# A change to a kernel

A Trainium2 kernel in Tile. Each change is traced through the code before it is run; then its result is given, and at the end why.

## The inputs

From the reference program:

~~~python
D_MODEL = 1024
BATCH = 1
SEQ = 1024
DEPTH = 1
DEC_BATCH = 8
DEC_SEQ = 16
PAST_LEN = 1024
CHUNK = 64
N_PAST_CHUNKS = 8
BAND = (N_PAST_CHUNKS + 1) * CHUNK
HEAD_DIM = 64
ATT_W = D_MODEL // 2
N_HEADS = ATT_W // HEAD_DIM
CONV_CH = D_MODEL - ATT_W
N_CONV_GROUPS = CONV_CH // HEAD_DIM
MIX_W = ATT_W + CONV_CH
PROJ_W = 3 * ATT_W + 3 * CONV_CH
CONV_W = 3
REL_CLIP = 128
D_FF = ((8 * D_MODEL // 3 + 127) // 128) * 128
EPS = 1e-6
NEG_INF = -1e30
SCALE = HEAD_DIM ** -0.5
kernel_name = "hybrid_streaming_encoder_step"
_first_inputs = setup_inputs
_narrow_inputs = setup_inputs
~~~

The reference program's inputs, by name, type and shape:

~~~text
x_prompt: float32 [1, 1024, 1024]
x_sample: float32 [8, 16, 1024]
cache_attn_k: float32 [1, 8, 512, 8, 64]
cache_attn_v: float32 [1, 8, 512, 8, 64]
state_mix_conv: float32 [1, 8, 2, 512]
state_ffn_conv: float32 [1, 8, 2, 5632]
ln1: float32 [1, 1024]
w_in: float32 [1, 1024, 3072]
rel_table: float32 [1, 8, 257]
conv_w: float32 [1, 3, 512]
attn_g: float32 [1, 512]
conv_g: float32 [1, 512]
w_out: float32 [1, 1024, 1024]
ln2: float32 [1, 1024]
w_up: float32 [1, 1024, 5632]
fconv_w: float32 [1, 3, 5632]
fconv_b: float32 [1, 5632]
w_down: float32 [1, 2816, 1024]
final_norm: float32 [1024]
~~~

## The kernel

This version passes the check below. Lines that stand in the diff are not repeated here, as marked.

~~~python
# ... lines 1 to 3 stand in the diff
import concourse.tile as tile
from concourse import mybir
from concourse._compat import with_exitstack
F32 = mybir.dt.float32
R32 = mybir.dt.float32r
AF = mybir.ActivationFunctionType
ALU = mybir.AluOpType
P = 128
D = 1024
KT = 8
NB = 3
BT = 384
TOK = 1152
SEQ = 1024
NS = 8
TS = 16
NF = 22
PAIRS = 4
PAST = 512
NK = PAST + TS
EXT = 2 + SEQ + NS * (TS + 2)
# ... lines 25 to 31 stand in the diff
    smp = t[:, 2 + SEQ :].rearrange("p (s w) -> p s w", w=TS + 2)
    return [((0, 256), t[:, 2 + 768 : 2 + SEQ]), ((256, 384), smp[:, :, 2 : TS + 2])]
def conv_parts(t, b):
    if b < 2:
        return [((0, BT), t[:, b * BT : (b + 1) * BT])]
    smp = t[:, 2 + SEQ : 2 + SEQ + NS * (TS + 2)].rearrange("p (s w) -> p s w", w=TS + 2)
    return [((0, 256), t[:, 768:SEQ]), ((256, 384), smp[:, :, 0:TS])]
def like(ap, ref):
    if len(ref.shape) == 3:
        return ap.rearrange("p (s t) -> p s t", t=TS)
    return ap
@with_exitstack
def body(ctx: ExitStack, tc: tile.TileContext, A: dict):
    nc = tc.nc
    PSUM = bass.MemoryType.PSUM
# ... lines 47 to 53 stand in the diff
    cst = cp.tile([P, C_END], F32, name="cst")
    vecs = cp.tile([P, 36], F32, name="vecs")
    cw = cp.tile([P, 4, 3], F32, name="cw")
    chist = cp.tile([P, 4, NS, 2], F32, name="chist")
    cpst = cp.tile([P, 4, 2], F32, name="cpst")
    fw = cp.tile([P, 2 * NF, 4], F32, name="fw")
    RB = cp.tile([P, TOK], F32, name="RB")
# ... lines 61 to 67 stand in the diff
    smask = cst[:, C_SM : C_SM + 4]
    ln1, ln2, fing = vecs[:, 0:8], vecs[:, 8:16], vecs[:, 16:24]
    again, cgain = vecs[:, 24:28], vecs[:, 28:32]
    def bank(name):
        return pa.tile([P, 512], F32, tag="a", name=name)
    def load_w(src, wh=None, wl=None):
        wr = wp.tile([P, 1024], F32, tag="wr", name="wr")
        sync.dma_start(wr, src)
        if wh is None:
            wh = wp.tile([P, 1024], R32, tag="wh", name="wh")
            wl = wp.tile([P, 1024], R32, tag="wl", name="wl")
        act.activation(wh, wr, AF.Copy)
        vec.tensor_tensor(wl, wr, wh.bitcast(F32), ALU.subtract)
        return wh, wl
    def mm3(ps, lh, ll, rh, rl, start, stop):
        pe.matmul(ps, lh, rh, start=start, stop=False)
        pe.matmul(ps, lh, rl, start=False, stop=False)
        pe.matmul(ps, ll, rh, start=False, stop=stop)
    def unit(w, H, L, b, order=range(KT)):
        wh, wl = w
        ps = bank("pu")[:, :BT]
        for n, k in enumerate(order):
            ks = slice(k * P, (k + 1) * P)
            bs = slice(b * BT, (b + 1) * BT)
# ... lines 92 to 155 stand in the diff
                sq = small("gsq")
                act.activation(sq, src[:, b * BT : (b + 1) * BT], AF.Square)
                pe.matmul(st[32 * b : 32 * b + 32, :BT], ind, sq, start=True, stop=True)
            ve = small("gve")
# ... lines 160 to 167 stand in the diff
                ex = bank("pe")[:, :BT]
                rs = slice(32 * b, 32 * b + 32)
                pe.matmul(ex, selr[rs], yh[rs], start=True, stop=False)
# ... lines 171 to 223 stand in the diff
            sync.dma_start(bt, A["tab"][h])
            pool.memset(bt[0:64, 576:640], NEG)
            pool.memset(bt[64:128, 0:64], NEG)
            return bt
        def softmax(S, bias, n, halves):
            SC = p2.tile([P, 640], F32, tag="P", name="SC", bufs=5)
            nm = p2.tile([P, 1], F32, tag="nm", name="nm", bufs=4)
            l = p2.tile([P, 1], F32, tag="l", name="l", bufs=4)
            if halves:
                m = n // 2
                src = S.rearrange("p (a c) -> p a c", a=2)[:, :, :m]
                dst = SC[:, :n].rearrange("p (a c) -> p a c", a=2)
                bias = bias.rearrange("p (a c) -> p a c", a=2)
            else:
                src, dst = S[:, :n], SC[:, :n]
            vec.tensor_tensor_reduce(
                out=dst, in0=src, in1=bias, scale=-1.0, scalar=3e38, op0=ALU.add, op1=ALU.min, accum_out=nm
            )
# ... lines 242 to 252 stand in the diff
                ks = slice(kt0 * P + off, kt0 * P + off + w)
                pe.matmul(S[:, dst : dst + w], q, KH[:, ks], start=True, stop=False)
# ... lines 255 to 281 stand in the diff
                for s in range(2):
                    sync.dma_start(kc[:, s, :PAST], A["kc"][g, 4 * j + 2 * q + s])
                    t0 = (4 * j + 2 * q + s) * TS
                    pool.tensor_copy(kc[:, s, PAST:], NKt[:, g, t0 : t0 + TS])
                vc = p2.tile([P, 2, 4, P], F32, tag="k4", name="VC", bufs=6)
                for s in range(2):
                    sync.dma_start(vc[:, s], A["vc"][g, 4 * j + 2 * q + s])
                KC.append(kc)
                VC.append(vc)
            qb = QB[j]
            for hd in range(2):
                rs = slice(64 * hd, 64 * hd + 64)
                pool.tensor_copy(
# ... lines 295 to 301 stand in the diff
                        S[32 * s : 32 * s + 32, 512 * hf : 512 * hf + 264],
                        qb[:, s],
                        KC[s // 2][:, s % 2, 264 * hf : 264 * hf + 264],
                        start=True,
# ... lines 306 to 319 stand in the diff
                for s in range(4):
                    pe.matmul(
                        O[32 * s : 32 * s + 32, :P],
                        PT[:, c * P + 32 * s : c * P + 32 * s + 32],
                        VC[s // 2][:, s % 2, c],
                        start=c == 0,
                        stop=False,
                    )
            pe.matmul(O[:, :P], PT[:, 512:640], VS[:, g * P : (g + 1) * P], start=False, stop=True)
            om = p2.tile([P, P], F32, tag="om", name="om")
            vec.scalar_tensor_tensor(om, O[:, :P], l, hmask, ALU.mult, ALU.mult)
# ... lines 331 to 336 stand in the diff
            for b in range(NB):
# ... lines 338 to 343 stand in the diff
            smp = ext[:, 2 + SEQ :].rearrange("p (s w) -> p s w", w=TS + 2)
            pool.tensor_copy(smp[:, :, 0:2], chist[:, j])
            for b in range(NB):
                ps = unit(wu, xh, xl, b)
                bs = slice(b * BT, (b + 1) * BT)
                hu = small("hu")
# ... lines 350 to 355 stand in the diff
            act.activation(cv[:, :CV], ext[:, 0:CV], AF.Copy, scale=cw[:, j, 0:1])
# ... lines 357 to 385 stand in the diff
                for hd in range(2):
# ... lines 387 to 399 stand in the diff
    def bank(name):
        flip[0] ^= 1
        return (pa if flip[0] else pb).tile([P, 512], F32, tag="a", name=name)
# ... lines 403 to 418 stand in the diff
        return ML[k // 4][:, k % 4]
    def h2h(k):
        return H2H[k // 4][:, k % 4]
    def h2l(k):
        return H2L[k // 4][:, k % 4]
    sqa = big3("sqa")
    for c in range(KT):
        w = load_w(A["wout"][c])
        x2 = big3("x2")
        sync.dma_start(x2[:, :TOK].rearrange("p (b t) -> p b t", b=NB), A["x"][:, :, c].rearrange("b p t -> p b t"))
        for b in range(NB):
            ps = unit(w, mh, ml, b)
            bs = slice(b * BT, (b + 1) * BT)
            vec.tensor_tensor(x2[:, bs], ps, x2[:, bs], ALU.add)
        pool.dma_start(x2d[c], x2[:, :TOK])
        act.activation(h2h(c), x2[:, :TOK], AF.Copy, scale=ln2[:, c : c + 1])
        vec.scalar_tensor_tensor(
            h2l(c), x2[:, :TOK], ln2[:, c : c + 1], h2h(c).bitcast(F32), ALU.mult, ALU.subtract
        )
        if c == 0:
            act.activation(sqa[:, :TOK], x2[:, :TOK], AF.Square)
        else:
# ... lines 441 to 461 stand in the diff
    fhist = p3.tile([P, 2 * NF, NS, 2], F32, tag="fhist", name="fhist")
    fpst = p3.tile([P, 2 * NF, 2], F32, tag="fpst", name="fpst")
    sync.dma_start(fhist, A["fhist"])
    U0, U1 = (hp.tile([P, 4 * TOK], R32, tag="H", name=f"U{i}") for i in range(2))
    AHL = [u.rearrange("p (a t) -> p a t", a=2) for u in (U0[:, : 2 * TOK], U0[:, 2 * TOK :], U1[:, : 2 * TOK])]
    W1 = p3.tile([P, 2048], R32, name="W1")
    WD = [(u[:, o : o + 1024], u[:, o + 1024 : o + 2048]) for u, o in ((U1, 2 * TOK), (W1, 0))]
    def up_tile(n):
        w = load_w(A["wup"][n])
        ext = big3("fe")
        pool.memset(ext[:, 0:2], 0.0)
        smp = ext[:, 2 + SEQ :].rearrange("p (s w) -> p s w", w=TS + 2)
        pool.tensor_copy(smp[:, :, 0:2], fhist[:, n])
        for b in range(NB):
            ps = unit(w, h2h, h2l, b)
            for (lo, hi), dst in ext_parts(ext, b):
                vec.tensor_tensor(dst, like(ps[:, lo:hi], dst), like(RB[:, b * BT + lo : b * BT + hi], dst), ALU.mult)
        pool.tensor_copy(fpst[:, n], ext[:, SEQ : SEQ + 2])
        pool.tensor_copy(fhist[:, n], smp[:, :, TS : TS + 2])
        cv = big3("fc")
        act.activation(cv[:, :CV], ext[:, 0:CV], AF.Identity, scale=fw[:, n, 0:1], bias=fw[:, n, 3:4])
        for i in (1, 2):
            vec.scalar_tensor_tensor(cv[:, :CV], ext[:, i : i + CV], fw[:, n, i : i + 1], cv[:, :CV], ALU.mult, ALU.add)
        return cv
    def act_tile(f, dst):
        ga = up_tile(f)
        act.activation(ga[:, :CV], ga[:, :CV], AF.Silu)
        va = up_tile(NF + f)
        m = va
        vec.tensor_tensor(m[:, :SEQ], ga[:, :SEQ], va[:, :SEQ], ALU.mult)
        gs, vs = (
            t[:, 2 + SEQ : 2 + SEQ + NS * (TS + 2)].rearrange("p (s w) -> p s w", w=TS + 2)[:, :, 0:TS] for t in (ga, va)
        )
        ms = ga[:, 0:P]
        vec.tensor_tensor(ms.rearrange("p (s t) -> p s t", t=TS), gs, vs, ALU.mult)
        for src, o, n in ((m, 0, SEQ), (ms, SEQ, P)):
            act.activation(dst[:, 0, o : o + n], src[:, :n], AF.Copy)
            vec.tensor_tensor(dst[:, 1, o : o + n], src[:, :n], dst[:, 0, o : o + n].bitcast(F32), ALU.subtract)
    def down(fs, dst, wd, border=False):
        units = [(c, b) for c in range(KT) for b in range(NB)]
        if border:
            units = [(c, b) for b in range(NB) for c in range(KT)]
        for c, b in units:
            ps = bank("pd")[:, :BT]
            bs = slice(b * BT, (b + 1) * BT)
            for n, (a, w) in enumerate(zip(dst, wd)):
                cs = slice(c * P, (c + 1) * P)
                mm3(ps, w[0][:, cs], w[1][:, cs], a[:, 0, bs], a[:, 1, bs], n == 0, n == len(dst) - 1)
            av = ACC[c // 4][:, c % 4, bs]
            vec.tensor_tensor(av, ps, av, ALU.add)
    prev = None
    for ch in range(NF // 2):
        fs = (2 * ch, 2 * ch + 1)
        dst = [AHL[f % 3] for f in fs]
        for n, f in enumerate(fs):
            act_tile(f, dst[n])
            if n == 0 and prev is not None:
# ... lines 519 to 546 stand in the diff
    i = {k: np.asarray(v) for k, v in inputs.items()}
    f32 = np.float32
    xs = np.concatenate([i["x_prompt"][0], i["x_sample"].reshape(NS * TS, D)], axis=0)
    cols = np.concatenate([np.arange(0, 1024), np.arange(1536, 3072)])
    def col_tiles(w):
        return w.reshape(KT, P, -1, P).transpose(2, 1, 0, 3).reshape(-1, P, KT * P)
# ... lines 553 to 559 stand in the diff
        cst[32 * b, C_SEL : C_SEL + 64] = 1.0
        cst[32 * b + 16, C_SEL + 64 : C_SEL + P] = 1.0
    cst[:, C_HM : C_HM + P] = (r[:, None] // 16 % 2) == (r[None, :] // 64)
    cst[:, C_ST : C_ST + 64] = (r[:, None] // 32 * 16 + r[:, None] % 16) == np.arange(64)[None, :]
    cst[:, C_SM : C_SM + 4] = (r[:, None] // 32) == np.arange(4)[None, :]
    def feat(v):
        return v.reshape(-1, P).T
    vecs = np.concatenate(
        [feat(i["ln1"]), feat(i["ln2"]), feat(i["final_norm"]), feat(i["attn_g"]), feat(i["conv_g"]), np.zeros((P, 4), f32)],
        axis=1,
    )
    tab = i["rel_table"][0]
    tab = tab[:, np.minimum(P + PAST + r[:, None] - np.arange(640)[None, :], 2 * P)]
    wv = i["w_in"][0][:, 1024:1536].reshape(2, 4, P, 2, 256).transpose(3, 0, 2, 1, 4).reshape(2, 2, P, 1024)
    kc = i["cache_attn_k"][0].reshape(NS, PAST, PAIRS, P).transpose(2, 0, 3, 1)
    vc = i["cache_attn_v"][0].reshape(NS, 4, P, PAIRS, P).transpose(3, 0, 2, 1, 4)
    ins = {
        "x": xs.reshape(NB, BT, KT, P).transpose(0, 3, 2, 1),
        "win": col_tiles(i["w_in"][0][:, cols]),
        "wv": wv,
        "wout": col_tiles(i["w_out"][0]),
        "wup": col_tiles(i["w_up"][0]),
        "wdn": i["w_down"][0].reshape(NF, P, D),
        "kc": kc,
        "vc": vc,
        "chist": i["state_mix_conv"][0].reshape(NS, 2, 4, P).transpose(3, 2, 0, 1),
        "fhist": i["state_ffn_conv"][0].reshape(NS, 2, 2 * NF, P).transpose(3, 2, 0, 1),
        "vecs": vecs,
        "cw": i["conv_w"][0].reshape(3, 4, P).transpose(2, 1, 0),
        "fw": np.concatenate([i["fconv_w"][0], i["fconv_b"]], axis=0).reshape(4, 2 * NF, P).transpose(2, 1, 0),
        "tab": tab,
        "cst": cst,
    }
    outs = {
        "y": (NB, P, KT, BT),
        "kout": (PAIRS, P, 640),
        "vout": (P, 5, 512),
        "cpout": (P, 4, 2),
        "csout": (P, 4, NS, 2),
        "fpout": (P, 2 * NF, 2),
        "fsout": (P, 2 * NF, NS, 2),
    }
    ins = {k: np.ascontiguousarray(v) for k, v in ins.items()}
    nc = bacc.Bacc("TRN2", target_bir_lowering=False, num_devices=1)
    A = {}
    for k, v in ins.items():
        A[k] = nc.dram_tensor("in_" + k, v.shape, mybir.dt.from_np(v.dtype), kind="ExternalInput").ap()
    for k, s in outs.items():
        A[k] = nc.dram_tensor("out_" + k, s, F32, kind="ExternalOutput").ap()
    with tile.TileContext(nc) as tc:
        body(tc, A)
    res = run_bass_kernel_spmd(nc, [{"in_" + k: v for k, v in ins.items()}], core_ids=[0]).results[0]
    o = {k: np.asarray(res["out_" + k]) for k in outs}
    y = o["y"].transpose(0, 3, 2, 1).reshape(TOK, D)
    kk = o["kout"].transpose(2, 0, 1).reshape(640, 8, 64)
    vv = o["vout"].transpose(1, 0, 2).reshape(640, 8, 64)
    cs = o["csout"].transpose(2, 3, 1, 0).reshape(NS, 2, 512)
    fs = o["fsout"].transpose(2, 3, 1, 0).reshape(NS, 2, 2 * NF * P)
    c = np.ascontiguousarray
    return (
        c(y[:SEQ][None]),
        c(y[SEQ:].reshape(NS, TS, D)),
        c(kk[None, None, :512]),
        c(vv[None, None, :512]),
        c(o["cpout"].transpose(2, 1, 0).reshape(1, 1, 2, 512)),
        c(o["fpout"].transpose(2, 1, 0).reshape(1, 1, 2, 2 * NF * P)),
        c(kk[512:].reshape(1, NS, TS, 8, 64)),
        c(vv[512:].reshape(1, NS, TS, 8, 64)),
        c(cs[None]),
        c(fs[None]),
    )
~~~

## The check

Each version is built for the chip and then run in the instruction-level simulator with its race detector on. The run must end, and the outputs must be finite and agree with the reference within bounds. A version can fail by a data race, a semaphore race, a deadlock, NaN or inf, wrong values, a read of memory that it has not written, or a refusal by the build. The simulator fills memory that was never written with NaN and refuses most reads of bytes that still belong to an earlier tile. Tile gives a tile its slot at its first write; tiles of one tag take their slots in the order in which the code first writes them, while other ready work may be reordered; a deadlock over slots is found when the kernel is built.

## Change 1, to the kernel above

~~~diff
--- before.py
+++ after.py
@@ -1,3 +1,4 @@
+from collections import deque
 from contextlib import ExitStack
 import numpy as np
 import concourse.bass as bass
@@ -25,7 +26,7 @@
 CV = EXT - 2
 EPS = 1e-6
 NEG = -1e30
-C_ID, C_ONE, C_IND, C_SEL, C_HM, C_ST, C_SM, C_END = 0, 128, 256, 288, 416, 544, 608, 612
+C_ID, C_ONE, C_IND, C_SEL, C_HM, C_ST, C_SM, C_SC, C_END = 0, 128, 129, 161, 289, 417, 481, 485, 486
 def ext_parts(t, b):
     if b < 2:
         return [((0, BT), t[:, 2 + b * BT : 2 + (b + 1) * BT])]
@@ -47,7 +48,7 @@
     act, vec, pool, pe, sync = nc.scalar, nc.vector, nc.gpsimd, nc.tensor, nc.sync
     cp = ctx.enter_context(tc.tile_pool(name="cp", bufs=1))
     wp = ctx.enter_context(tc.tile_pool(name="wp", bufs=2))
-    hp = ctx.enter_context(tc.tile_pool(name="hp", bufs=6))
+    hp = ctx.enter_context(tc.tile_pool(name="hp", bufs=5))
     pa = ctx.enter_context(tc.tile_pool(name="pa", bufs=4, space=PSUM))
     dp = ctx.enter_context(tc.tile_pool(name="dp", bufs=1, space=bass.MemoryType.DRAM))
     x2d = [dp.tile([P, TOK], F32, name=f"x2d{c}", tag=f"x2d{c}") for c in range(KT)]
@@ -61,7 +62,8 @@
     RT = cp.tile([P, 9], F32, name="RT")
     selr = cp.tile([P, P], R32, name="selr")
     ident = cst[:, C_ID : C_ID + P]
-    ones = cst[:, C_ONE : C_ONE + P]
+    selc = cst[:, C_SC : C_SC + 1]
+    allone = cp.tile([P, P], F32, name="allone")
     ind = cst[:, C_IND : C_IND + 32]
     hmask = cst[:, C_HM : C_HM + P]
     selt = cst[:, C_ST : C_ST + 64]
@@ -92,64 +94,72 @@
             mm3(ps, wh[:, ks], wl[:, ks], H(k)[:, bs], L(k)[:, bs], n == 0, n == KT - 1)
         return ps
     def rsqrt(tp, ve, out, npart=P, tag="h", width=BT, bufs=4):
-        r = tp.tile([P, width], F32, tag=tag, name="rsr", bufs=bufs)[:npart]
-        t = tp.tile([P, width], F32, tag=tag, name="rst", bufs=bufs)[:npart]
+        r = tp.tile([P, width], F32, tag=tag, name="rsr", bufs=bufs)[:npart, : ve.shape[1]]
+        t = tp.tile([P, width], F32, tag=tag, name="rst", bufs=bufs)[:npart, : ve.shape[1]]
         act.activation(r, ve, AF.Sqrt)
         vec.reciprocal(r, r)
         vec.tensor_tensor(t, r, r, ALU.mult)
         vec.scalar_tensor_tensor(t, t, -0.5, ve, ALU.mult, ALU.mult)
         vec.scalar_tensor_tensor(out, t, 1.5, r, ALU.add, ALU.mult)
-    def token_rstd(tp, s1, out, tag="h"):
-        ps = bank("pr")[:, :BT]
-        pe.matmul(ps, ones, s1, start=True, stop=True)
-        ve = tp.tile([P, BT], F32, tag=tag, name="rve", bufs=4)
-        vec.tensor_scalar(ve, ps, EPS, None, ALU.add)
-        rsqrt(tp, ve, out, tag=tag)
-    def sum8(sq):
-        vec.tensor_tensor(sq[:, 0:4], sq[:, 0:4], sq[:, 4:8], ALU.add)
-        vec.tensor_tensor(sq[:, 0:2], sq[:, 0:2], sq[:, 2:4], ALU.add)
-        vec.tensor_tensor(sq[:, 0], sq[:, 0], sq[:, 1], ALU.add)
-        return sq[:, 0]
+    def rstd_of(tp, rows, weight, rt, bank):
+        n = len(rows)
+        ps = bank("rs")
+        for t, row in enumerate(rows):
+            pe.matmul(ps[:, t : t + 1], row, weight, start=True, stop=True)
+        ve = tp.tile([P, 9], F32, tag="rv", name="ve", bufs=4)[:, :n]
+        vec.tensor_scalar(ve, ps[:, :n], EPS, None, ALU.add)
+        rsqrt(tp, ve, rt, tag="rv", width=9, bufs=4)
+        for lo in range(0, n, 3):
+            ps = bank("rb")
+            for t in range(lo, lo + 3):
+                d = tp.tile([P, P], F32, tag="rd", name="rd", bufs=2)
+                vec.tensor_scalar(d, allone, rt[:, t : t + 1], None, ALU.mult)
+                pe.matmul(ps[:, (t - lo) * P : (t - lo + 1) * P], d, ident, start=True, stop=True)
+            yield lo // 3, ps[:, :BT]
+    def block_rstd(tp, part, sq, rt, bank):
+        st = bank("st")
+        for k in range(KT):
+            c = slice(32 * (k % 4), 32 * (k % 4) + 32)
+            pe.matmul(st[c, :BT], allone[:, :32], sq(k), start=k < 4, stop=k >= 4)
+        act.activation(part, st[:, :BT], AF.Copy)
+        rows = [part[:, t * P : (t + 1) * P] for t in range(3)]
+        ((_, ps),) = rstd_of(tp, rows, selc, rt, bank)
+        return ps
     XH = [hp.tile([P, 4, TOK], R32, tag="H", name=f"XH{i}") for i in range(2)]
     XL = [hp.tile([P, 4, TOK], R32, tag="H", name=f"XL{i}") for i in range(2)]
     def xh(k):
         return XH[k // 4][:, k % 4]
     def xl(k):
         return XL[k // 4][:, k % 4]
-    with tc.tile_pool(name="p1", bufs=2) as p1:
-        for b in range(NB):
-            xr = p1.tile([P, KT, BT], F32, tag="xr", name="xr")
-            for q in range(2):
-                sync.dma_start(xr[:, 4 * q : 4 * q + 4], A["x"][b, :, 4 * q : 4 * q + 4])
-                if b == 0 and q == 0:
-                    pool.dma_start(vecs, A["vecs"])
-                    pool.dma_start(cst, A["cst"])
-            bs = slice(b * BT, (b + 1) * BT)
-            for k in range(KT):
-                act.activation(xh(k)[:, bs], xr[:, k], AF.Copy, scale=ln1[:, k : k + 1])
-                vec.scalar_tensor_tensor(
-                    xl(k)[:, bs], xr[:, k], ln1[:, k : k + 1], xh(k)[:, bs].bitcast(F32), ALU.mult, ALU.subtract
-                )
-            sq = p1.tile([P, KT, BT], F32, tag="sq", name="sq", bufs=1)
-            act.activation(sq, xr, AF.Square)
-            token_rstd(p1, sum8(sq), RB[:, bs])
-        pool.dma_start(cw, A["cw"])
-        pool.dma_start(chist, A["chist"])
-        pool.dma_start(fw, A["fw"])
-        ps = bank("prt")
-        for tt in range(9):
-            pe.matmul(ps[:, tt : tt + 1], RB[:, tt * P : (tt + 1) * P], ident[:, 0:1], start=True, stop=True)
-        vec.tensor_copy(RT, ps[:, :9])
-        vec.tensor_copy(selr, cst[:, C_SEL : C_SEL + P])
-    VF = hp.tile([P, 9, 512], F32, tag="H", name="VF")
     AR = hp.tile([P, 4, TOK], F32, tag="H", name="AR")
     with ExitStack() as s2:
         p2 = s2.enter_context(tc.tile_pool(name="p2", bufs=1))
-        pst = s2.enter_context(tc.tile_pool(name="pst", bufs=2, space=PSUM))
+        pst = s2.enter_context(tc.tile_pool(name="pst", bufs=1, space=PSUM))
         def big(dt=F32, name="t"):
             return p2.tile([P, EXT], dt, tag="t", name=name, bufs=3)
-        def small(name):
-            return p2.tile([P, BT], F32, tag="h", name=name, bufs=4)
+        def small(name, dt=F32):
+            return p2.tile([P, BT], dt, tag="h", name=name, bufs=4)
+        def half(name):
+            return p2.tile([P, 9 * 256], F32, tag="V2", name=name, bufs=2)
+        def load_x(b, late=()):
+            xr = [p2.tile([P, 2, BT], F32, tag="k4", name="xr", bufs=6) for _ in range(4)]
+            for q in range(4):
+                sync.dma_start(xr[q], A["x"][b, :, 2 * q : 2 * q + 2])
+                for f in late[q : q + 1]:
+                    f()
+            return xr
+        def split_x(b, xr):
+            bs = slice(b * BT, (b + 1) * BT)
+            for k in range(KT):
+                v = xr[k // 2][:, k % 2]
+                act.activation(xh(k)[:, bs], v, AF.Copy, scale=ln1[:, k : k + 1])
+                vec.scalar_tensor_tensor(
+                    xl(k)[:, bs], v, ln1[:, k : k + 1], xh(k)[:, bs].bitcast(F32), ALU.mult, ALU.subtract
+                )
+            for q in range(4):
+                act.activation(xr[q], xr[q], AF.Square)
+            ps = block_rstd(p2, small("rp"), lambda k: xr[k // 2][:, k % 2], RT[:, 3 * b : 3 * b + 3], bank)
+            vec.tensor_copy(RB[:, bs], ps)
         def group_norm(src, gain):
             st = bank("pg")
             for b in range(NB):
@@ -160,8 +170,7 @@
             vec.tensor_scalar(ve[:96], st[:96, :BT], EPS, None, ALU.add)
             y = small("gy")
             rsqrt(p2, ve[:96], y[:96], 96)
-            yh = p2.tile([P, BT], R32, tag="h", name="yh", bufs=4)
-            yl = p2.tile([P, BT], R32, tag="h", name="yl", bufs=4)
+            yh, yl = small("yh", R32), small("yl", R32)
             act.activation(yh[:96], y[:96], AF.Copy)
             vec.tensor_tensor(yl[:96], y[:96], yh[:96].bitcast(F32), ALU.subtract)
             for b in range(NB):
@@ -171,53 +180,69 @@
                 pe.matmul(ex, selr[rs], yl[rs], start=False, stop=True)
                 v = src[:, b * BT : (b + 1) * BT]
                 vec.scalar_tensor_tensor(v, v, gain, ex, ALU.mult, ALU.mult)
+        VH = {}
+        def v_tile(hf, w, tt):
+            ps = bank("pv")[:, :256]
+            for k in range(KT):
+                wh, wl = w[k // 4]
+                ks = slice((k % 4) * 256, (k % 4 + 1) * 256)
+                xs = slice(tt * P, (tt + 1) * P)
+                pe.matmul(ps, xh(k)[:, xs], wh[:, ks], start=k == 0, stop=False)
+                pe.matmul(ps, xl(k)[:, xs], wh[:, ks], start=False, stop=False)
+                pe.matmul(ps, xh(k)[:, xs], wl[:, ks], start=False, stop=k == KT - 1)
+            act.activation(VH[hf][:, tt * 256 : (tt + 1) * 256], ps, AF.Copy, scale=RT[:, tt : tt + 1])
+        def v_done(hf):
+            v = VH[hf].rearrange("p (t c) -> p t c", t=9)
+            pool.dma_start(A["vout"][:, :, hf * 256 : (hf + 1) * 256], v[:, 4:9])
+            pool.tensor_copy(VS[:, hf * 256 : (hf + 1) * 256], v[:, 8])
         def v_half(hf):
             w = [load_w(A["wv"][hf, q]) for q in range(2)]
+            VH[hf] = half(f"VH{hf}")
             for tt in range(9):
-                ps = bank("pv")[:, :256]
-                for k in range(KT):
-                    wh, wl = w[k // 4]
-                    ks = slice((k % 4) * 256, (k % 4 + 1) * 256)
-                    xs = slice(tt * P, (tt + 1) * P)
-                    pe.matmul(ps, xh(k)[:, xs], wh[:, ks], start=k == 0, stop=False)
-                    pe.matmul(ps, xl(k)[:, xs], wh[:, ks], start=False, stop=False)
-                    pe.matmul(ps, xh(k)[:, xs], wl[:, ks], start=False, stop=k == KT - 1)
-                act.activation(VF[:, tt, hf * 256 : (hf + 1) * 256], ps, AF.Copy, scale=RT[:, tt : tt + 1])
+                v_tile(hf, w, tt)
+                yield
+            v_done(hf)
         NQ = p2.tile([P, PAIRS, P], F32, name="NQ")
         NKt = p2.tile([P, PAIRS, P], F32, name="NKt")
         VS = p2.tile([P, 512], F32, name="VS")
         QB = [p2.tile([P, 4, 32], F32, name=f"QB{j}") for j in range(2)]
         NP = [p2.tile([P, NS, TS], F32, name=f"NP{j}") for j in range(2)]
-        for j in range(2):
-            pool.memset(QB[j], 0.0)
-            pool.memset(NP[j], 0.0)
+        QK = {}
+        def q_block(w, QF, b):
+            ps = unit(w, xh, xl, b)
+            bs = slice(b * BT, (b + 1) * BT)
+            vec.scalar_tensor_tensor(QF[:, bs], ps, 0.125, RB[:, bs], ALU.mult, ALU.mult)
+        def k_block(w, KF, b):
+            ps = unit(w, xh, xl, b)
+            bs = slice(b * BT, (b + 1) * BT)
+            vec.tensor_tensor(KF[:, bs], ps, RB[:, bs], ALU.mult)
+        def qk_done(g, QF, KF):
+            pool.dma_start(A["kout"][g], KF[:, 512:TOK])
+            pool.tensor_copy(NQ[:, g], QF[:, SEQ:TOK])
+            pool.tensor_copy(NKt[:, g], KF[:, SEQ:TOK])
+            QK[g] = QF, KF
         def project_qk(g):
             wq = load_w(A["win"][g])
             QF = big(name="QF")
             for b in range(NB):
-                ps = unit(wq, xh, xl, b)
-                bs = slice(b * BT, (b + 1) * BT)
-                vec.scalar_tensor_tensor(QF[:, bs], ps, 0.125, RB[:, bs], ALU.mult, ALU.mult)
+                q_block(wq, QF, b)
+                yield
             wk = load_w(A["win"][4 + g])
             KF = big(name="KF")
             for b in range(NB):
-                ps = unit(wk, xh, xl, b)
-                bs = slice(b * BT, (b + 1) * BT)
-                vec.tensor_tensor(KF[:, bs], ps, RB[:, bs], ALU.mult)
-            pool.dma_start(A["kout"][g], KF[:, 512:TOK])
-            pool.tensor_copy(NQ[:, g], QF[:, SEQ:TOK])
-            pool.tensor_copy(NKt[:, g], KF[:, SEQ:TOK])
-            return QF, KF
+                k_block(wk, KF, b)
+                yield
+            qk_done(g, QF, KF)
         def stacks(QF, KF, hd):
             own = slice(64 * hd, 64 * hd + 64)
             oth = slice(64 - 64 * hd, 128 - 64 * hd)
             QS, KH, KL = (p2.tile([P, SEQ], R32, tag="k4", name=n, bufs=6) for n in ("QS", "KH", "KL"))
+            act.activation(KH[own], KF[own, :SEQ], AF.Copy)
+            sync.dma_start(KH[oth].bitcast(F32), KH[own].bitcast(F32))
+            vec.tensor_tensor(KL[own], KF[own, :SEQ], KH[own].bitcast(F32), ALU.subtract)
+            sync.dma_start(KL[oth].bitcast(F32), KL[own].bitcast(F32))
             act.activation(QS[own], QF[own, :SEQ], AF.Copy)
             vec.tensor_tensor(QS[oth], QF[own, :SEQ], QS[own].bitcast(F32), ALU.subtract)
-            act.activation(KH[own], KF[own, :SEQ], AF.Copy)
-            vec.tensor_tensor(KL[own], KF[own, :SEQ], KH[own].bitcast(F32), ALU.subtract)
-            sync.dma_start(KH[oth].bitcast(F32), KH[own].bitcast(F32))
-            sync.dma_start(KL[oth].bitcast(F32), KL[own].bitcast(F32))
             return QS, KH, KL
         def load_bias(h):
             bt = p2.tile([P, 640], F32, tag="P", name="bt", bufs=5)
@@ -242,11 +267,11 @@
             act.activation(SC[:, :n], SC[:, :n], AF.Exp, bias=nm, scale=-1.0, accum_out=l)
             vec.reciprocal(l, l)
             return SC, l
-        def prompt_tile(g, hd, i, st, bt):
+        def prompt_front(i, st, bt):
             QS, KH, KL = st
             kt0 = max(0, i - 4)
             n = (i - kt0 + 1) * P
-            S = pst.tile([P, 1024], F32, tag="st", name="S")
+            S = pst.tile([P, 1024], F32, tag="S", name="S")
             q = QS[:, i * P : (i + 1) * P]
             parts = [(0, 0, n)] if n <= 512 else [(0, 0, 320), (512, 320, 320)]
             for dst, off, w in parts:
@@ -255,27 +280,27 @@
                 pe.matmul(S[:, dst : dst + w], q, KL[:, ks], start=False, stop=True)
             SC, l = softmax(S, bt[:, 640 - n : 640], n, n > 512)
             pool.tensor_scalar(SC[:, :n], SC[:, :n], l, 0.0, ALU.mult, ALU.add)
-            T = pst.tile([P, 1024], F32, tag="st", name="T")
-            for c in range(n // P):
+            return SC, kt0, n // P
+        def prompt_back(SC, n):
+            T = pst.tile([P, 1024], F32, tag="T", name="T")
+            for c in range(n):
                 pe.transpose(T[:, c * P : (c + 1) * P], SC[:, c * P : (c + 1) * P], ident)
-            act.activation(SC[:, :n], T[:, :n], AF.Copy)
-            return SC, kt0, n // P
-        def prompt_head_pair(g, i, st, bts):
-            pt = [prompt_tile(g, hd, i, st[hd], bts[hd]) for hd in range(2)]
+            act.activation(SC[:, : n * P], T[:, : n * P], AF.Copy)
+        def prompt_pv(g, i, pt):
             O = bank("po")
             kt0, n = pt[0][1:]
             for c in range(n):
                 for hd in range(2):
-                    col = (2 * g + hd) * 64
+                    col = (kt0 + c) * 256 + (2 * (g % 2) + hd) * 64
                     pe.matmul(
                         O[64 * hd : 64 * hd + 64, :P],
-                        VF[:, kt0 + c, col : col + 64],
+                        VH[g // 2][:, col : col + 64],
                         pt[hd][0][:, c * P : (c + 1) * P],
                         start=c == 0,
                         stop=c == n - 1,
                     )
             vec.tensor_copy(AR[:, g, i * P : (i + 1) * P], O[:, :P])
-        def sample_unit(g, j):
+        def sample_front(g, j, SB):
             KC, VC = [], []
             for q in range(2):
                 kc = p2.tile([P, 2, NK], F32, tag="k4", name="KC", bufs=6)
@@ -295,7 +320,7 @@
                     qb[rs, :, 16 * hd : 16 * hd + 16],
                     NQ[rs, g, j * 64 : j * 64 + 64].rearrange("p (s t) -> p s t", t=TS),
                 )
-            S = pst.tile([P, 1024], F32, tag="st", name="S")
+            S = pst.tile([P, 1024], F32, tag="S", name="S")
             for hf in range(2):
                 for s in range(4):
                     pe.matmul(
@@ -306,14 +331,15 @@
                         stop=True,
                     )
             SC, l = softmax(S, SB[:, :NK], NK, True)
-            np_ = NP[j]
             for s in range(4):
-                pool.tensor_scalar(np_[:, 4 * j + s], SC[:, PAST:NK], smask[:, s : s + 1], 0.0, ALU.mult, ALU.add)
-            T = pst.tile([P, 1024], F32, tag="st", name="T")
+                pool.tensor_scalar(NP[j][:, 4 * j + s], SC[:, PAST:NK], smask[:, s : s + 1], 0.0, ALU.mult, ALU.add)
+            return SC, l, VC
+        def sample_back(g, j, SC, l, VC):
+            T = pst.tile([P, 1024], F32, tag="T", name="T")
             for c in range(4):
                 pe.transpose(T[:, c * P : (c + 1) * P], SC[:, c * P : (c + 1) * P], ident)
-            pe.transpose(T[:, 512:640], np_.rearrange("p s t -> p (s t)"), ident)
-            PT = p2.tile([P, 640], F32, tag="P", name="PT", bufs=5)
+            pe.transpose(T[:, 512:640], NP[j].rearrange("p s t -> p (s t)"), ident)
+            PT = SC
             act.activation(PT, T[:, :640], AF.Copy)
             O = bank("pso")
             for c in range(4):
@@ -331,6 +357,7 @@
             O2 = bank("pso2")
             pe.matmul(O2[:, :64], om, selt, start=True, stop=True)
             act.activation(AR[:, g, SEQ + 64 * j : SEQ + 64 * j + 64], O2[:, :64], AF.Copy)
+        ZH = {}
         def mixer(j):
             wc = load_w(A["win"][12 + j])
             cf = big(name="cf")
@@ -338,6 +365,7 @@
                 ps = unit(wc, xh, xl, b)
                 bs = slice(b * BT, (b + 1) * BT)
                 vec.tensor_tensor(cf[:, bs], ps, RB[:, bs], ALU.mult)
+                yield
             wu = load_w(A["win"][16 + j])
             ext = big(name="ext")
             pool.memset(ext[:, 0:2], 0.0)
@@ -350,6 +378,7 @@
                 vec.tensor_tensor(hu, ps, RB[:, bs], ALU.mult)
                 for (lo, hi), dst in ext_parts(ext, b):
                     vec.tensor_tensor(dst, like(hu[:, lo:hi], dst), like(cf[:, b * BT + lo : b * BT + hi], dst), ALU.mult)
+                yield
             pool.tensor_copy(cpst[:, j], ext[:, SEQ : SEQ + 2])
             pool.tensor_copy(chist[:, j], smp[:, :, TS : TS + 2])
             cv = big(name="cv")
@@ -357,29 +386,90 @@
             for i in (1, 2):
                 vec.scalar_tensor_tensor(cv[:, :CV], ext[:, i : i + CV], cw[:, j, i : i + 1], cv[:, :CV], ALU.mult, ALU.add)
             wb = load_w(A["win"][8 + j])
+            if j % 2 == 0:
+                ZH[j // 2] = half(f"ZH{j // 2}")
+            z = ZH[j // 2][:, (j % 2) * TOK : (j % 2 + 1) * TOK]
             for b in range(NB):
                 ps = unit(wb, xh, xl, b)
                 bs = slice(b * BT, (b + 1) * BT)
                 zb = small("zb")
                 vec.tensor_tensor(zb, ps, RB[:, bs], ALU.mult)
                 for (lo, hi), c in conv_parts(cv, b):
-                    vec.tensor_tensor(like(ZR[:, j, b * BT + lo : b * BT + hi], c), like(zb[:, lo:hi], c), c, ALU.mult)
-            group_norm(ZR[:, j], cgain[:, j : j + 1])
-        def prompt_attention(g, QF, KF):
+                    vec.tensor_tensor(like(z[:, b * BT + lo : b * BT + hi], c), like(zb[:, lo:hi], c), c, ALU.mult)
+                yield
+            group_norm(z, cgain[:, j : j + 1])
+        fillers = deque()
+        def fill(n):
+            while n > 0 and fillers:
+                try:
+                    next(fillers[0])
+                    n -= 1
+                except StopIteration:
+                    fillers.popleft()
+        def drain():
+            while fillers:
+                fill(1)
+        def prompt_attention(g, rate):
             bts = [load_bias(2 * g + hd) for hd in range(2)]
-            st = [stacks(QF, KF, hd) for hd in range(2)]
+            st = [stacks(*QK[g], hd) for hd in range(2)]
+            todo, prev, owed = [], None, 0.0
             for i in range(8):
-                prompt_head_pair(g, i, st, bts)
-        qk = project_qk(0)
-        v_half(0)
-        prompt_attention(0, *qk)
-        v_half(1)
-        pool.tensor_copy(VS, VF[:, 8])
-        pool.dma_start(A["vout"], VF[:, 4:9])
-        for g in range(1, PAIRS):
-            qk = project_qk(g)
-            prompt_attention(g, *qk)
-        ZR = hp.tile([P, 4, TOK], F32, tag="H", name="ZR")
+                for hd in range(2):
+                    cur = (i, hd, prompt_front(i, st[hd], bts[hd]))
+                    owed += rate
+                    fill(int(owed))
+                    owed -= int(owed)
+                    if prev is not None:
+                        back(g, prev, todo)
+                    prev = cur
+            fill(1)
+            back(g, prev, todo)
+        def back(g, item, todo):
+            i, hd, (SC, kt0, n) = item
+            prompt_back(SC, n)
+            todo.append((SC, kt0, n))
+            if hd == 1:
+                prompt_pv(g, i, todo)
+                todo.clear()
+        def consts():
+            pool.dma_start(vecs, A["vecs"])
+            pool.dma_start(cst, A["cst"])
+        xr = load_x(0, [consts])
+        wq, wk = load_w(A["win"][0]), load_w(A["win"][4])
+        split_x(0, xr)
+        pool.memset(allone, 1.0)
+        for j in range(2):
+            pool.memset(QB[j], 0.0)
+            pool.memset(NP[j], 0.0)
+        QF, KF = big(name="QF"), big(name="KF")
+        q_block(wq, QF, 0)
+        k_block(wk, KF, 0)
+        split_x(1, load_x(1))
+        q_block(wq, QF, 1)
+        k_block(wk, KF, 1)
+        split_x(2, load_x(2))
+        vec.tensor_copy(selr, cst[:, C_SEL : C_SEL + P])
+        pool.dma_start(cw, A["cw"])
+        pool.dma_start(chist, A["chist"])
+        pool.dma_start(fw, A["fw"])
+        q_block(wq, QF, 2)
+        k_block(wk, KF, 2)
+        qk_done(0, QF, KF)
+        for _ in v_half(0):
+            pass
+        fillers.extend([v_half(1), project_qk(1)])
+        prompt_attention(0, 15 / 16)
+        drain()
+        fillers.append(project_qk(2))
+        prompt_attention(1, 6 / 16)
+        drain()
+        fillers.extend([mixer(0), project_qk(3)])
+        prompt_attention(2, 15 / 16)
+        drain()
+        fillers.append(mixer(1))
+        prompt_attention(3, 9 / 16)
+        fillers.extend([mixer(2), mixer(3)])
+        prev = None
         for g in range(PAIRS):
             SB = p2.tile([P, 640], F32, tag="P", name="SB", bufs=5)
             for s in range(4):
@@ -387,13 +477,21 @@
                     r0 = 32 * s + 16 * hd
                     sync.dma_start(SB[r0 : r0 + 16, :NK], A["tab"][2 * g + hd, 0:TS, :NK])
             for j in range(2):
-                sample_unit(g, j)
-            group_norm(AR[:, g], again[:, g : g + 1])
-            mixer(g)
+                cur = (g, j, *sample_front(g, j, SB))
+                fill(2)
+                if prev is not None:
+                    sample_back(*prev)
+                    if prev[1] == 1:
+                        group_norm(AR[:, prev[0]], again[:, prev[0] : prev[0] + 1])
+                prev = cur
+        fill(1)
+        sample_back(*prev)
+        group_norm(AR[:, 3], again[:, 3:4])
+        drain()
         pool.dma_start(A["cpout"], cpst)
         pool.dma_start(A["csout"], chist)
     ctx2 = ctx.enter_context(ExitStack())
-    hq = ctx2.enter_context(tc.tile_pool(name="hq", bufs=2))
+    hq = ctx2.enter_context(tc.tile_pool(name="hq", bufs=3))
     p3 = ctx2.enter_context(tc.tile_pool(name="p3", bufs=1))
     pb = ctx2.enter_context(tc.tile_pool(name="pb", bufs=4, space=PSUM))
     flip = [0]
@@ -403,16 +501,17 @@
     def big3(name):
         return p3.tile([P, EXT], F32, tag="t", name=name, bufs=4)
     MH, ML = [], []
-    for src in (AR, ZR):
+    zr = [ZH[j // 2][:, (j % 2) * TOK : (j % 2 + 1) * TOK] for j in range(4)]
+    for src in ([AR[:, k] for k in range(4)], zr):
         h_ = hp.tile([P, 4, TOK], R32, tag="H", name="MH")
         l_ = hp.tile([P, 4, TOK], R32, tag="H", name="ML")
         for k in range(4):
-            act.activation(h_[:, k], src[:, k], AF.Copy)
-            vec.tensor_tensor(l_[:, k], src[:, k], h_[:, k].bitcast(F32), ALU.subtract)
+            act.activation(h_[:, k], src[k], AF.Copy)
+            vec.tensor_tensor(l_[:, k], src[k], h_[:, k].bitcast(F32), ALU.subtract)
         MH.append(h_)
         ML.append(l_)
     H2H = [hq.tile([P, 4, TOK], R32, tag="H", name="H2Ha"), hp.tile([P, 4, TOK], R32, tag="H", name="H2Hb")]
-    H2L = [hq.tile([P, 4, TOK], R32, tag="H", name="H2La"), hp.tile([P, 4, TOK], R32, tag="H", name="H2Lb")]
+    H2L = [hq.tile([P, 4, TOK], R32, tag="H", name="H2La"), hq.tile([P, 4, TOK], R32, tag="H", name="H2Lb")]
     def mh(k):
         return MH[k // 4][:, k % 4]
     def ml(k):
@@ -441,21 +540,9 @@
             sq = big3("sq")
             act.activation(sq[:, :TOK], x2[:, :TOK], AF.Square)
             pool.tensor_tensor(sqa[:, :TOK], sqa[:, :TOK], sq[:, :TOK], ALU.add)
-    def token_rstd3(s1, out):
-        ps = bank("pr")[:, :BT]
-        pe.matmul(ps, ones, s1, start=True, stop=True)
-        t4 = big3("rt")
-        ve = t4[:, 0:BT]
-        vec.tensor_scalar(ve, ps, EPS, None, ALU.add)
-        r, t = t4[:, BT : 2 * BT], t4[:, 2 * BT : 3 * BT]
-        act.activation(r, ve, AF.Sqrt)
-        vec.reciprocal(r, r)
-        vec.tensor_tensor(t, r, r, ALU.mult)
-        vec.scalar_tensor_tensor(t, t, -0.5, ve, ALU.mult, ALU.mult)
-        vec.scalar_tensor_tensor(out, t, 1.5, r, ALU.add, ALU.mult)
-    for b in range(NB):
-        bs = slice(b * BT, (b + 1) * BT)
-        token_rstd3(sqa[:, bs], RB[:, bs])
+    rows = [sqa[:, t * P : (t + 1) * P] for t in range(9)]
+    for b, ps in rstd_of(p3, rows, cst[:, C_ONE : C_ONE + 1], RT, bank):
+        vec.tensor_copy(RB[:, b * BT : (b + 1) * BT], ps)
     ACC = [hp.tile([P, 4, TOK], F32, tag="H", name=f"ACC{i}") for i in range(2)]
     for c in range(KT):
         sync.dma_start(ACC[c // 4][:, c % 4], x2d[c])
@@ -519,28 +606,19 @@
                 down(*prev)
         prev = (fs, dst, [load_w(A["wdn"][f], *WD[n]) for n, f in enumerate(fs)])
     down(*prev, border=True)
-    sqa = big3("sqa2")
     sync.dma_start(A["fpout"], fpst)
     sync.dma_start(A["fsout"], fhist)
     for b in range(NB):
         bs = slice(b * BT, (b + 1) * BT)
-        for q in range(2):
-            s3 = [big3("sq3") for _ in range(2)]
-            for h_ in range(2):
-                v = s3[h_][:, : 2 * BT].rearrange("p (a t) -> p a t", a=2)
-                act.activation(v, ACC[q][:, 2 * h_ : 2 * h_ + 2, bs], AF.Square)
-            vec.tensor_tensor(s3[0][:, : 2 * BT], s3[0][:, : 2 * BT], s3[1][:, : 2 * BT], ALU.add)
-            if q == 0:
-                vec.tensor_tensor(sqa[:, bs], s3[0][:, :BT], s3[0][:, BT : 2 * BT], ALU.add)
-            else:
-                vec.tensor_tensor(sqa[:, bs], sqa[:, bs], s3[0][:, :BT], ALU.add)
-                vec.tensor_tensor(sqa[:, bs], sqa[:, bs], s3[0][:, BT : 2 * BT], ALU.add)
-        token_rstd3(sqa[:, bs], RB[:, bs])
+        sq = hq.tile([P, KT, BT], F32, tag="H", name="sq3")
+        for c in range(KT):
+            act.activation(sq[:, c], ACC[c // 4][:, c % 4, bs], AF.Square)
+        ps = block_rstd(p3, big3("rp")[:, :BT], lambda k: sq[:, k], RT[:, 3 * b : 3 * b + 3], bank)
         for c in range(KT):
             av = ACC[c // 4][:, c % 4, bs]
-            vec.scalar_tensor_tensor(av, av, fing[:, c : c + 1], RB[:, bs], ALU.mult, ALU.mult)
-        for q in range(2):
-            sync.dma_start(A["y"][b, :, 4 * q : 4 * q + 4], ACC[q][:, :, bs])
+            vec.scalar_tensor_tensor(av, av, fing[:, c : c + 1], ps, ALU.mult, ALU.mult)
+        for q in range(4):
+            sync.dma_start(A["y"][b, :, 2 * q : 2 * q + 2], ACC[q // 2][:, 2 * (q % 2) : 2 * (q % 2) + 2, bs])
 def kernel(**inputs):
     import concourse.bacc as bacc
     from concourse.bass_utils import run_bass_kernel_spmd
@@ -553,7 +631,8 @@
     cst = np.zeros((P, C_END), f32)
     r = np.arange(P)
     cst[:, C_ID : C_ID + P] = np.eye(P)
-    cst[:, C_ONE : C_ONE + P] = 1.0 / D
+    cst[:, C_ONE] = 1.0 / D
+    cst[::32, C_SC] = 1.0 / D
     cst[:64, C_IND : C_IND + 16] = 1.0 / 64
     cst[64:, C_IND + 16 : C_IND + 32] = 1.0 / 64
     for b in range(4):
~~~

### Trace

1. The diff, hunk by hunk.
- Import of `deque`. Constants: `C_ONE` shrinks to one column, `C_SC` is new, `C_END` becomes 486.
- `hp` goes from 6 slots to 5. `ones` is replaced by `selc` and a new tile `allone` [128,128] in `cp`.
- `token_rstd`/`sum8` become `rstd_of`/`block_rstd` (bank "a"; tags "rv" and "rd"). Pool `p1` goes, and x is loaded through tag "k4".
- `pst` becomes one "S" and one "T" of two banks each. `VF` becomes `VH` and `ZR` becomes `ZH`, both under tag "V2" of `p2`.
- Projections, V halves and mixers become generators run by `fill`. Attention splits into front and back halves.
- The start sequence is rewritten. `hq` goes from 2 slots to 3. The output phase reads `zr` views of `ZH`. The final norm uses `block_rstd`. The host fills `C_ONE` and `C_SC`.

2. Constant columns. The offsets are ID 0, ONE 128, IND 129..160, SEL 161..288, HM 289..416, ST 417..480, SM 481..484 and SC 485. The widths 128, 1, 32, 128, 128, 64, 4 and 1 fill 486 exactly. The host writes `cst[::32, C_SC] = 1.0 / D`, which is rows 0, 32, 64 and 96.

3. Norm arithmetic. `block_rstd` runs k=0..3 with `start=k < 4` into quadrants 0, 32, 64 and 96. Then k=4..7 accumulate, k=4 into quadrant 0 and k=7 into quadrant 96. Does one start clear another group's bits? By the Trainium skill's PSUM page, a clear covers the bank on written quadrants only, so the four groups are independent. Each row of a quadrant holds the sum over two k values. `selc` picks one row per quadrant and divides by 1024, giving a mean square [128,1] per 128 tokens. With n=3 the generator yields once, so `((_, ps),)` unpacks. The diagonal matrix `d` [128,128], as stationary operand against `ident`, gives d.T, whose entry at row t would be rstd only on column t if `allone` were a diagonal. It is not: `d[p,c] = rt[p]`, so d.T[m,n] = rt[n]. That is the wanted broadcast over partitions.

4. Who writes `allone`, and when? Its readers are `pe.matmul(st[c, :BT], allone[:, :32], sq(k), ...)` and `vec.tensor_scalar(d, allone, rt[:, t : t + 1], ...)`. The only writer printed is `pool.memset(allone, 1.0)`. The start sequence reads:
 - `xr = load_x(0, [consts])`
 - `wq, wk = load_w(A["win"][0]), load_w(A["win"][4])`
 - `split_x(0, xr)`
 - `pool.memset(allone, 1.0)`

 `split_x(0, xr)` calls `block_rstd` directly; it is a plain function, not a deferred generator. The matmul for k=0 is therefore traced while `allone` has had no write. Dependencies follow the traced order, so the memset becomes a later write held behind these reads, not a producer for them. The eight matmuls of block 0 read bytes that nobody wrote, and so do the three `d` builds. Could an unseen line fill it earlier? The declaration hunk shows `cp.tile` with only `RT`, `selr`, `ident`, `selc`, `ind`, `hmask` and `selt` around it. The lines before the call stand in the diff, and none writes it. This is certain on every schedule.

5. Other first reads in that sequence. `vecs` and `cst` are DMA'd by `consts` inside `load_x(0)`, ahead of `ln1`, `selc` and `ident`. `selr` is written before any `group_norm`. `RT` is written through `rsqrt(..., rt)` before `v_tile`. `QB` and `NP` are cleared before the sample units. Only `allone` is out of order.

6. Space in phase two, bytes per partition, rounded up to 32.
 - `cp`: 1952+160+64+256+32+704+4608+64+512+512 = 8864.
 - `wp`: 24576. `hp`: 5·18432 = 92160.
 - `p2`: t 14112, h 6144, V2 18432, k4 25344, P 12800, nm and l 256, om 512, NQ/NKt/VS 6144, QB and NP 2048, rv 256, rd 1024, which is 87072.

 The total is 212672 against about 212,800 (208 KiB), so it just fits, with less than 200 to spare. Phase three: 125600 + hq 55296 + t 18816 + fhist 2816 + fpst 352 + W1 8192 + rv and rd 1280 = 212352, which also fits. PSUM is 4+2+2 = 8 banks, and later 4+4.

7. Slots.
 - Tag "P" in prompt attention: two biases, then at `front(1,0)` the tiles SC00, SC01 and SC10, five in all. `back` of (0,1) then frees two.
 - "k4" in sample: the previous unit's two VC plus four new tiles make six.
 - "V2": `ZH0` is first written in mixer(0) during pair 2, after `VH0`'s last use in pair 1. `ZH1` is written in mixer(2), after pair 3.
 - `NP[0]` is rewritten in `front(g+1,0)`, after `back(g,0)` has read it.
 - "wh/wl": wq and wk hold both slots until block 2, and nothing else loads weights meanwhile. No cycle appears.

8. `ZH` after its pool. `ZH` belongs to `p2`, which closes with `s2`. The body then opens `hq` and `p3` over that space and only afterwards runs `act.activation(h_[:, k], src[k], AF.Copy)` with `src` = `zr`. These are reads of tiles whose pool has ended. Does anything order them against the new owners, `x2` by DMA or `H2Ha`? No printed line does. Whether the builder refuses such a read or leaves stale bytes is not shown, and the Trainium skill does not say. It is a second suspect of the same family, met much later.

9. Engine legality. The final `scalar_tensor_tensor(av, av, fing, ps, ...)` has one PSUM tensor input, so it is legal. GpSimd touches no PSUM in the new lines. The sample PT overwrites SC after its transposes have read it, and the vector clock orders that.

10. Weighing. The `allone` read in step 4 comes first and on every schedule, within the first block's statistics. Its content would be the NaN fill, so NaN is the neighbouring label, but the root event is a read of memory before its first write. The `ZH` read after release comes later and points the same way. The forecast is a failure on an unwritten read.

Verdict before the run: it reads memory that it has not written, or goes out of bounds (chance of passing: 4 in 100).

### Result

The version read memory that it had not written, or went out of bounds.

~~~text
RuntimeError: Attempt to read data for sbuf tensor allone_86 (id: 15) accessed memory that's uninitialized
~~~

## Trying a fix

Step 4 found it: `allone_86` is the tile `allone`, read inside `split_x(0, xr)` before `pool.memset(allone, 1.0)`. The memset must precede that call. Step 8's suspect, `zr` read after `p2` closes, is also mended: the `MH`/`ML` loop moves into the `s2` block.

~~~diff
--- before.py
+++ after.py
@@ -437,6 +437,6 @@
         xr = load_x(0, [consts])
         wq, wk = load_w(A["win"][0]), load_w(A["win"][4])
+        pool.memset(allone, 1.0)
         split_x(0, xr)
-        pool.memset(allone, 1.0)
         for j in range(2):
             pool.memset(QB[j], 0.0)
@@ -491,4 +491,14 @@
         pool.dma_start(A["cpout"], cpst)
         pool.dma_start(A["csout"], chist)
+        MH, ML = [], []
+        zr = [ZH[j // 2][:, (j % 2) * TOK : (j % 2 + 1) * TOK] for j in range(4)]
+        for src in ([AR[:, k] for k in range(4)], zr):
+            h_ = hp.tile([P, 4, TOK], R32, tag="H", name="MH")
+            l_ = hp.tile([P, 4, TOK], R32, tag="H", name="ML")
+            for k in range(4):
+                act.activation(h_[:, k], src[k], AF.Copy)
+                vec.tensor_tensor(l_[:, k], src[k], h_[:, k].bitcast(F32), ALU.subtract)
+            MH.append(h_)
+            ML.append(l_)
     ctx2 = ctx.enter_context(ExitStack())
     hq = ctx2.enter_context(tc.tile_pool(name="hq", bufs=3))
@@ -501,14 +511,4 @@
     def big3(name):
         return p3.tile([P, EXT], F32, tag="t", name=name, bufs=4)
-    MH, ML = [], []
-    zr = [ZH[j // 2][:, (j % 2) * TOK : (j % 2 + 1) * TOK] for j in range(4)]
-    for src in ([AR[:, k] for k in range(4)], zr):
-        h_ = hp.tile([P, 4, TOK], R32, tag="H", name="MH")
-        l_ = hp.tile([P, 4, TOK], R32, tag="H", name="ML")
-        for k in range(4):
-            act.activation(h_[:, k], src[k], AF.Copy)
-            vec.tensor_tensor(l_[:, k], src[k], h_[:, k].bitcast(F32), ALU.subtract)
-        MH.append(h_)
-        ML.append(l_)
     H2H = [hq.tile([P, 4, TOK], R32, tag="H", name="H2Ha"), hp.tile([P, 4, TOK], R32, tag="H", name="H2Hb")]
     H2L = [hq.tile([P, 4, TOK], R32, tag="H", name="H2La"), hq.tile([P, 4, TOK], R32, tag="H", name="H2Lb")]
~~~

The memset now precedes every read of `allone`, so those reads depend on it. The `MH` and `ML` tiles stay in `hp`, whose five slots hold XH, XL and AR; the four XH and XL slots are free after `drain()`, so the move adds no tile and no bytes. The remaining risk is a later fault that the first message hid. A pass is likelier than not. Chance of passing: 80 in 100.

The patched version passed the check.

The run confirms that writing `allone` ahead of `split_x(0, xr)` cures the reported fault and that the patched version, with both hunks in it, shows no other in the simulator; the patched version was not run on a chip. Nothing of the change is given up. The `MH`/`ML` hunk was not tested alone, so "is also mended" is not proven: no run showed a fault there. The memset could also stand before `load_x(0, [consts])`.

## Why change 1 failed

Tile takes its dependencies from the traced order: a write recorded later is held behind earlier reads of the same bytes and cannot supply them.

The old kernel was protected because its `ones` was a slice of `cst`, loaded by DMA before the first `token_rstd`.

A chip would be harmed as well (not run): the block 0 sums and `d` tiles would come from whatever SBUF held, giving wrong `RT` and `RB` unless those bytes were 1.0.

The trace in hindsight. The forecast was right. Step 4 decided it, by listing the start sequence and noting that `split_x` is not deferred. Its counts, eight matmuls and three `d` builds for block 0, hold.

Step 3 says "The diagonal matrix `d`"; every entry of row p is `rt[p]`, as the same step later works out, and its broadcast result stands.

Step 8 asks whether anything orders the `ZH` reads against the new owners and answers "No printed line does". No such line is needed: Tile makes the first write of a tile placed on bytes of an earlier one wait for that tile's last use, and these reads are traced before `x2` and `H2Ha` are written. So step 10's "points the same way" is unsupported. The patched version moved those reads, so its run does not judge their old place.

The totals 212672 and 212352 recount correctly, and the pass of the patched version, which adds no tile, bears out the fit and the slot orders of step 7.

To carry over. When a tile is added or gets a new writer, or when calls are reordered, find the first call that reads the tile, including through plain helper functions, and check that a write of the bytes it reads is recorded before it.
